# A change to a kernel

A Trainium2 kernel in raw Bass. Each change is traced through the code before it is run; then its result is given, and at the end why.

## The inputs

From the reference program:

~~~python
D_MODEL = 1024
BATCH = 1
SEQ = 1024
DEPTH = 1
CHUNK = 64
HEAD_DIM = 64
A_Q_HEADS = 8
A_KV_HEADS = 2
A_GROUP = A_Q_HEADS // A_KV_HEADS
WINDOW = 128
WIN_CHUNKS = WINDOW // CHUNK
KEY_SPAN = WIN_CHUNKS * CHUNK
B_HEADS = 4
B_V_DIM = 2 * HEAD_DIM
Q_BLOCK = 128
D_FF = 4 * D_MODEL
PLE_DIM = 256
NUM_BUCKETS = 32
MAX_DISTANCE = 128
N_BIAS_HEADS = A_Q_HEADS + B_HEADS
A_Q_W = A_Q_HEADS * HEAD_DIM
A_KV_W = A_KV_HEADS * HEAD_DIM
B_QK_W = B_HEADS * 2 * HEAD_DIM
B_V_W = B_HEADS * B_V_DIM
IN_W = A_Q_W + 2 * A_KV_W + 2 * B_QK_W + B_V_W
MIX_W = A_Q_W + B_V_W
EPS = 1e-6
kernel_name = "hybrid_swa_sink_diffattn_block"
_drawn_inputs = setup_inputs
def setup_inputs(seed: int = 0) -> dict:
    key = jax.random.key(seed)
    ks = jax.random.split(key, 20)
    f32 = jnp.float32
    nrm = lambda k, shape, s: jax.random.normal(k, shape, f32) * s
    gain = lambda k, shape: 1.0 + 0.05 * jax.random.normal(k, shape, f32)
    return {
        "x": nrm(ks[0], (BATCH, SEQ, D_MODEL), 1.0),
        "p": nrm(ks[1], (DEPTH, BATCH, SEQ, PLE_DIM), 1.0),
        "attn_norm_g": gain(ks[2], (DEPTH, D_MODEL)),
        "w_in": nrm(ks[3], (DEPTH, D_MODEL, IN_W), D_MODEL ** -0.5),
        "rel_bias": nrm(ks[4], (NUM_BUCKETS, N_BIAS_HEADS), 0.5),
        "sinks": nrm(ks[5], (DEPTH, A_Q_HEADS), 1.0),
        "lam_q1": nrm(ks[6], (DEPTH, HEAD_DIM), 0.1),
        "lam_k1": nrm(ks[7], (DEPTH, HEAD_DIM), 0.1),
        "lam_q2": nrm(ks[8], (DEPTH, HEAD_DIM), 0.1),
        "lam_k2": nrm(ks[9], (DEPTH, HEAD_DIM), 0.1),
        "subln_g": gain(ks[10], (DEPTH, B_V_DIM)),
        "w_out": nrm(ks[11], (DEPTH, MIX_W, D_MODEL), MIX_W ** -0.5),
        "mlp_norm_g": gain(ks[12], (DEPTH, D_MODEL)),
        "w_up": nrm(ks[13], (DEPTH, D_MODEL, D_FF), D_MODEL ** -0.5),
        "w_down": nrm(ks[14], (DEPTH, D_FF, D_MODEL), D_FF ** -0.5),
        "ple_norm_g": gain(ks[15], (DEPTH, D_MODEL)),
        "w_ple_gate": nrm(ks[16], (DEPTH, D_MODEL, D_MODEL), D_MODEL ** -0.5),
        "w_ple_proj": nrm(ks[17], (DEPTH, PLE_DIM, D_MODEL), PLE_DIM ** -0.5),
        "final_norm_g": gain(ks[18], (D_MODEL,)),
    }
def setup_inputs(seed=0):
    import zlib
    import numpy as np
    out = dict(_drawn_inputs(seed))
    spreads = {}
    factors = {'sinks': 8.0, 'lam_q1': 104.816, 'lam_k2': 101.248, 'ple_norm_g': 23.09, 'lam_k1': 2.943}
    for name, (base, spread) in spreads.items():
        noise = np.random.default_rng([zlib.crc32(name.encode()), seed]).standard_normal(out[name].shape)
        drawn = base * np.exp(spread * noise) if base else spread * noise
        out[name] = __import__('jax').numpy.asarray(drawn.astype(out[name].dtype))
    for name, factor in factors.items():
        out[name] = (out[name] * factor).astype(out[name].dtype)
    return out
~~~

## The kernel

This version passes the check below. Parts that the changes do not touch are left out, as marked.

~~~python
from contextlib import ExitStack
import numpy as np
import concourse.bass as bass
from concourse import mybir
ALU = mybir.AluOpType
ACT = mybir.ActivationFunctionType
F32 = mybir.dt.float32
F32R = mybir.dt.float32r
AX_X = mybir.AxisListType.X
P = 128
T = 1024
D = 1024
DT = D // P
TT = T // P
HALF = T // 2
HD = 64
A_HEADS, A_KV, B_HEADS = 8, 2, 4
FF = 4096
CHUNKS = 4
PLE = 256
EPS = 1e-6
NEG = -1e30
LAM_INIT = 0.8 - 0.6 * 1.0
NBUCKET = 32
LINE = 384
VA, KA, VB, QA, QB, KB = 0, 1, 2, 6, 10, 14
V_TILES = (VA, VB, VB + 1, VB + 2, VB + 3)
N_IN = 18
# ... lines 29 to 32 left out
N_BLOCKS = GATE0 + DT
AU = 2 * TT
ORDER = (0, 7, 1, 6, 2, 5, 3, 4)
ROUNDS = [(qb + 4) // 4 for qb in ORDER]
Y_DVE, Y_ACT = (0, 2, 3, 5, 6, 7), (1, 4)
SPLIT = 5
BEFORE = [sum(ROUNDS[:k]) for k in range(TT)]
HEAD_ROUNDS = sum(ROUNDS)
# ... lines 41 to 54 left out
def build(nc, x, p, attn_norm_g, w_in, rel_bias, sinks, lam_q1, lam_k1, lam_q2, lam_k2, subln_g, w_out,
          mlp_norm_g, w_up, w_down, ple_norm_g, w_gate, w_ple, final_norm_g, onehot, out):
    ctx = ExitStack()
    with ctx:
        base = [(nc.sbuf_base + 63) // 64 * 64]
        def area(size):
            at = base[0]
            base[0] += size
            return at
        def at(name, shape, dtype, offset):
            return nc.alloc_sbuf_tensor_at(name, shape, dtype, offset=offset)
        def sem(name):
            return ctx.enter_context(nc.semaphore(name))
        KB_ = 1024
# ... lines 69 to 92 left out
        o_b = at("o_b", [P, 2 * T], F32, a_h + 20 * KB_)
        o_n = at("o_n", [P, T], F32, a_h + 28 * KB_)
# ... lines 95 to 99 left out
        o_a = at("o_a", [P, 512], F32, a_rstd)
# ... lines 101 to 108 left out
        def small(name, n, parts=P):
            return at(name, [parts, n], F32, area((4 * n + 31) // 32 * 32))
# ... lines 111 to 118 left out
        den, den_t, rden = small("den", 8), small("den_t", 8), small("rden", 8)
# ... lines 120 to 123 left out
        rs_b = small("rs_b", 8)
        mhalf, gb = small("mhalf", 8), small("gb", 1)
        assert base[0] <= nc.sbuf_usable_end, base[0] - nc.sbuf_usable_end
        ps = ctx.enter_context(nc.psum_tensor("ps", [P, 8 * 512], F32))
        def bank(b, n=1):
            return ps[:, 512 * b:512 * (b + n)]
        def y_banks(t):
            return bank((0, 4, 2)[t % 3], 2)
        def e_at(k, t):
            return T + t * T if k % 2 else t * HALF
        def s_at(k, t):
            return (2 + 2 * t) * 512 if k % 2 else t * 512
        h_save = nc.dram_tensor("h_save", [P, DT * T], F32).ap()
        line_rows = nc.dram_tensor("line_rows", [12 * P * LINE], F32).ap()
# ... lines 138 to 140 left out
        ps_free = sem("ps_free")
# ... lines 142 to 165 left out
        a_s, a_m, a_e, a_t, a_at, a_o, a_on, a_x, a_u_ok, a_r = (
            sem("a_s"), sem("a_m"), sem("a_e"), sem("a_t"), sem("a_at"), sem("a_o"), sem("a_on"), sem("a_x"),
            sem("a_u_ok"), sem("a_r"))
# ... lines 169 to 171 left out
        b_sq, b_ss, b_mean, b_rt = sem("b_sq"), sem("b_ss"), sem("b_mean"), sem("b_rt")
        b_on, b_x, b_hi = sem("b_on"), sem("b_x"), sem("b_hi")
# ... lines 174 to 186 left out
        def kview(w):
            return w.rearrange("(k p) n -> p k n", p=P)
# ... lines 189 to 192 left out
            def raw(s):
                return w_raw[:, s * D:(s + 1) * D].rearrange("p (k m) -> p k m", m=P)
            def load(b, s, src, wait=True):
                if wait:
                    sp.wait_ge(lo_done, b - 1)
                for k in range(0, DT, 4):
                    sp.dma_start(raw(s)[:, k:k + 4, :], src[:, k:k + 4, :]).then_inc(raw_full[s], 16)
            def load_qa(b, s):
                sp.wait_ge(lo_done, b - 1)
                for g in range(2):
                    c = (4 * g + b - QA) * HD
                    sp.dma_start(raw(s)[:, :, g * HD:(g + 1) * HD], win_v[:, :, c:c + HD]).then_inc(raw_full[s], 16)
            def rows(w, n):
                return w.rearrange("(j q) -> j q", q=P) if n > 1 else w.rearrange("(j q) -> j q", j=1)
# ... lines 207 to 264 left out
            def load_pw(j, s):
                sp.dma_start(pw_raw[:, 2 * s * P:(2 * s + 2) * P].rearrange("p (k m) -> p k m", m=P),
                             wple_v[:, :, bass.ds(j * P, P)]).then_inc(pw_full[s], 16)
# ... lines 268 to 283 left out
        def _(pool):
            def split_lo(b, s):
                pool.wait_ge(hi_done, b + 1)
                nc.gpsimd.tensor_tensor(w_lo[:, s * D:(s + 1) * D], w_raw[:, s * D:(s + 1) * D],
                                        w_hi[:, s * D:(s + 1) * D].bitcast(F32), ALU.subtract).then_inc(lo_done, 1)
# ... lines 289 to 302 left out
            def root(n):
                pool.wait_ge(mean_ok, n)
                nc.gpsimd.tensor_tensor(rs8[:, :], mean[:, :], mhalf[:, :], ALU.pow).then_inc(pow_ok, 1)
            root(1)
            with pool.Fori(1, KB // 2) as i:
                for s in range(2):
                    split_lo(2 * i + s, s)
            pool.wait_ge(x_ss, TT)
            nc.gpsimd.memset(qs[:, :], 0.0).then_inc(qs_zero, 1)
            pool.wait_ge(bias_in, 12 * 16)
            ba = bias_a[:, :].rearrange("p (i k) -> p i k", k=256)
            bb = bias_b[:, :].rearrange("p (i k) -> p i k", k=256)
            nc.gpsimd.memset(bb[0:64, :, 192:256], NEG).then_inc(bias_ok, 1)
            nc.gpsimd.memset(ba[0:64, :, 0:64], NEG).then_inc(bias_ok, 1)
            nc.gpsimd.memset(ba[0:64, :, 192:256], NEG).then_inc(bias_ok, 1)
            pool.wait_ge(bias_ok, 3)
            pool.wait_ge(qs_zero, 1)
            nc.gpsimd.memset(ba[64:128, :, 0:128], NEG).then_inc(bias_ok, 1)
            pool.wait_ge(bias_ok, 4)
            pool.wait_ge(ps_free, QB)
            q3 = qkv[:, :].rearrange("p (j t) -> p j t", t=T)
            qs3 = qs[:, :].rearrange("p (j t) -> p j t", t=P)
            def stage_a(i, more=True):
                for g in range(2):
                    if more:
                        pool.wait_ge(a_s, 2 * i - 1 + g)
                        pool.wait_ge(qs_ok, 2 * i + g)
                    elif g:
                        pool.wait_ge(qs_ok, 1)
                    nc.gpsimd.tensor_copy(qs3[g * HD:(g + 1) * HD, 4 * g:4 * g + 4, :],
                                          q3[g * HD:(g + 1) * HD, QA:QA + 4, bass.ds(i * P, P)]).then_inc(qs_ok, 1)
            stage_a(0, more=False)
            pool.wait_ge(qs_ok, 2)
# ... lines 336 to 338 left out
            with pool.Fori(1, TT) as i:
                stage_a(i)
            def stage_b(hh, k, reuse=True):
                u = TT * hh + k
                if reuse:
                    pool.wait_ge(a_s, AU + 2 * (u - 4) + 2)
                for t in range(2):
                    pool.wait_ge(qs_ok, AU + 2 * u + t)
                    nc.gpsimd.tensor_copy(qs3[t * HD:(t + 1) * HD, 4 * t + k % 4, :],
                                          qkv[t * HD:(t + 1) * HD, bass.ds((QB + hh) * T + ORDER[k] * P, P)]
                                          ).then_inc(qs_ok, 1)
            def square_b(hh):
                pool.wait_ge(b_oc, TT * (hh + 1))
                nc.gpsimd.tensor_tensor(o_sq[:, :], o_b[:, bass.ds((hh % 2) * T, T)], o_b[:, bass.ds((hh % 2) * T, T)],
                                        ALU.mult).then_inc(b_sq, 1)
                pool.wait_ge(b_sq, hh + 1)
            def root_b(hh):
                pool.wait_ge(b_mean, hh + 1)
                nc.gpsimd.tensor_tensor(rs_b[:, :], ssq[:, :], mhalf[:, :], ALU.pow).then_inc(b_rt, 1)
                pool.wait_ge(b_rt, hh + 1)
            pool.wait_ge(a_s, 2 * TT)
            pool.wait_ge(ps_free, KB)
            for k in range(4):
                stage_b(0, k, reuse=False)
            for k in range(4, 8):
                stage_b(0, k)
            pool.wait_ge(qs_ok, AU + 2 * TT)
            for s in range(2):
                split_lo(OUT0 + s, s)
            with pool.Fori(0, B_HEADS - 1) as hh:
# ... lines 369 to 373 left out
                for k in range(6, 8):
                    stage_b(hh + 1, k)
            pool.wait_ge(qs_ok, AU + 2 * TT * B_HEADS)
            square_b(B_HEADS - 1)
            root_b(B_HEADS - 1)
            def square(b, j, n, clears):
                pool.wait_ge(ps_free, b + 1)
                pool.wait_ge(sq_ok, n + clears)
                hj = h[:, bass.ds(j * T, T)]
                nc.gpsimd.tensor_tensor(sqt[:, :], hj, hj, ALU.mult).then_inc(sq_t, 1)
                pool.wait_ge(sq_t, n + 1)
                nc.gpsimd.tensor_tensor(acc[:, :], acc[:, :], sqt[:, :], ALU.add).then_inc(sq_ok, 1)
            def clear_acc(stats):
                pool.wait_ge(stat, stats)
                nc.gpsimd.memset(acc[:, :], 0.0).then_inc(sq_ok, 1)
            pool.wait_ge(b_m, 2 * TT * B_HEADS)
            pool.wait_ge(a_s, AU + 2 * TT * B_HEADS)
            nc.gpsimd.memset(acc[:, :], 0.0).then_inc(sq_ok, 1)
            with pool.Fori(0, DT // 2) as i:
                for s in range(2):
                    split_lo(OUT0 + 2 * i + s + 2, s)
                    square(OUT0 + 2 * i + s, 2 * i + s, 2 * i + s, 1)
            def up(c):
                with pool.Fori(0, DT // 2) as i:
                    for s in range(2):
                        b = MLP0 + 2 * DT * c + 2 * i + s
                        split_lo(b + 2, s)
                        pool.wait_ge(ps_free, b + 1)
                        tj = temp[:, s * T:(s + 1) * T]
                        nc.gpsimd.tensor_tensor(tj, tj, tj, ALU.mult).then_inc(z_sq, 1)
            root(2)
            with pool.Fori(0, CHUNKS - 1) as c:
# ... lines 406 to 418 left out
            def split_pw_lo(j, s):
                pool.wait_ge(pw_hi, j + 1)
                w = slice(2 * s * P, (2 * s + 2) * P)
                nc.gpsimd.tensor_tensor(u_lo[:, 2 * T + 2 * s * P:2 * T + (2 * s + 2) * P], pw_raw[:, w],
                                        u_hi[:, 2 * T + 2 * s * P:2 * T + (2 * s + 2) * P].bitcast(F32),
                                        ALU.subtract).then_inc(pw_lo, 1)
# ... lines 425 to 434 left out
            for n, t in enumerate(Y_ACT):
                pool.wait_ge(y_act, n + 1)
                yt = y_out[:, t * D:(t + 1) * D]
                nc.gpsimd.tensor_tensor(yt, yt, g_fin[:, :], ALU.mult).then_inc(y_pool, 1)
        @block.scalar
        def _(act):
            def split_hi(b, s, wait=True):
                if wait:
                    act.wait_ge(blk_done, b - 1)
                act.wait_ge(raw_full[s], 16 * (b - s + 2))
                nc.scalar.copy(w_hi[:, s * D:(s + 1) * D], w_raw[:, s * D:(s + 1) * D]).then_inc(hi_done, 1)
            def take_rstd(n, bank_):
                act.wait_ge(rs_ps, n)
                nc.scalar.copy(rstd[:, :], bank(bank_, 2)).then_inc(rstd_ok, 1)
            def gain_hi(t):
                act.wait_ge(x_g, t + 1)
                s = t % 2
                nc.scalar.copy(u_hi[:, :].rearrange("p (j t) -> p j t", t=T)[:, :, t * P:(t + 1) * P],
                               temp[:, s * T:(s + 1) * T].rearrange("p (j t) -> p j t", t=P)).then_inc(x_hi, 1)
            for t in range(TT):
# ... lines 455 to 461 left out
                if 2 <= t < 4:
                    split_hi(t - 2, t - 2, wait=False)
            gain_hi(TT - 1)
            act.wait_ge(lam_p, 1)
# ... lines 466 to 471 left out
            for i, v in enumerate(V_TILES):
                act.wait_ge(v_tr, i + 1)
                nc.scalar.copy(qkv[:, v * T:(v + 1) * T], bank(4 + 2 * (i % 2), 2)).then_inc(v_cp, 1)
            split_hi(9, 1)
            with act.Fori(5, N_IN // 2) as i:
                for s in range(2):
                    split_hi(2 * i + s, s)
            def exp_a(i, g):
                act.wait_ge(a_m, 2 * i + g + 1)
                for j in range(4):
                    nc.scalar.activation(e_buf[:, g * T + j * 256:g * T + (j + 1) * 256],
                                         ps[:, g * T + j * 256:g * T + (j + 1) * 256], ACT.Exp,
                                         bias=nmax_k[:, 4 * g + j:4 * g + j + 1],
                                         accum_out=den[:, 4 * g + j:4 * g + j + 1])
                nc.scalar.activation(esink[:, 4 * g:4 * g + 4], dsink[:, 4 * g:4 * g + 4], ACT.Exp).then_inc(a_e, 1)
            def evac_a(i, g):
                act.wait_ge(a_t, 2 * i + g + 1)
                nc.scalar.copy(at_buf[:, g * T:(g + 1) * T], bank(4, 2)).then_inc(a_at, 1)
            exp_a(0, 0)
            with act.Fori(0, TT - 1) as i:
                evac_a(i, 0)
                exp_a(i, 1)
                evac_a(i, 1)
                exp_a(i + 1, 0)
            evac_a(TT - 1, 0)
            exp_a(TT - 1, 1)
            evac_a(TT - 1, 1)
            def exp_b(hh, k, t):
                n = (ORDER[k] + 1) * P
                act.wait_ge(b_m, 2 * (TT * hh + k) + t + 1)
                e, sc, s = e_at(k, t), s_at(k, t), 2 * (k % 2) + t
                nc.scalar.activation(e_buf[:, e:e + n], ps[:, sc:sc + n], ACT.Exp, bias=nmax[:, s:s + 1],
                                     accum_out=den_t[:, s:s + 1]).then_inc(a_e, 1)
            def evac_b(hh, k, r):
                n = (ORDER[k] + 1) * P
                act.wait_ge(b_t, HEAD_ROUNDS * hh + BEFORE[k] + r + 1)
                w = min(HALF, n - r * HALF)
                a = (k % 2) * HALF + r * HALF
                nc.scalar.copy(at_buf[:, a:a + w], ps[:, 6 * 512:6 * 512 + w]).then_inc(a_at, 1)
            def take_b(hh, k):
                s = 2 * (k % 4)
                act.wait_ge(b_o, TT * hh + k + 1)
                nc.scalar.activation(o_b[:, bass.ds((hh % 2) * T + ORDER[k] * P, P)], ps[:, 7 * 512:7 * 512 + P], ACT.Copy,
                                     scale=rden[:, s:s + 1]).then_inc(b_oc, 1)
            def head_hi(hh, r, bank_=7):
                act.wait_ge(b_x, 2 * hh + r + 1)
                nc.scalar.activation(u_hi[:, bass.ds((4 + hh) * T + r * HALF, HALF)], bank(bank_), ACT.Copy,
                                     scale=gb[:, 0:1]).then_inc(b_hi, 1)
            def step_b(hh, k, ahead=True, prev=None):
                h1, k1 = (hh, k + 1) if k < 7 else (hh + 1, 0)
                h2, k2 = (hh, k + 2) if k < 6 else (hh + 1, k - 6)
                evac_b(hh, k, 0)
                if prev is not None and k >= 3:
                    head_hi(prev, k - 3)
                if ahead or k < 7:
                    exp_b(h1, k1, 1)
                if ROUNDS[k] == 2:
                    evac_b(hh, k, 1)
                if ahead:
                    exp_b(h2, k2, 0)
                if k or prev is not None:
                    take_b(*((hh, k - 1) if k else (prev, TT - 1)))
# ... lines 534 to 549 left out
            def gained_hi(b, j, dst, g0, n):
                act.wait_ge(ps_free, b + 1)
                nc.scalar.activation(dst[:, bass.ds(j * T, T)], h[:, bass.ds(j * T, T)], ACT.Copy,
                                     scale=g_col[:, bass.ds(g0 + j, 1)]).then_inc(act_hi, 1)
# ... lines 554 to 557 left out
            def up_step(c, i, s):
                b = MLP0 + 2 * DT * c + 2 * i + s
                split_hi(b + 2, s)
                act.wait_ge(z_sq, DT * c + 2 * i + s + 1)
                nc.scalar.copy(u_hi[:, bass.ds((2 * i + s) * T, T)], temp[:, s * T:(s + 1) * T]).then_inc(z_hid, 1)
            def up(c, first=0):
                with act.Fori(first, DT // 2) as i:
                    for s in range(2):
                        up_step(c, i, s)
# ... lines 567 to 572 left out
            def down(c):
                with act.Fori(0, DT // 2) as i:
                    for s in range(2):
                        split_hi(MLP0 + 2 * DT * c + DT + 2 * i + s + 2, s)
# ... lines 577 to 586 left out
            def split_pw_hi(j, s, wait=True):
                if wait:
                    act.wait_ge(ple_done, j - 1)
                act.wait_ge(pw_full[s], 8 * (j - s + 2))
                nc.scalar.copy(u_hi[:, 2 * T + 2 * s * P:2 * T + (2 * s + 2) * P],
                               pw_raw[:, 2 * s * P:(2 * s + 2) * P]).then_inc(pw_hi, 1)
# ... lines 593 to 599 left out
            def sigmoid(n, s):
                act.wait_ge(gt_r, n + 1)
                tj = temp[:, s * T:(s + 1) * T]
                nc.scalar.activation(tj, tj, ACT.Sigmoid).then_inc(gt_s, 1)
# ... lines 604 to 620 left out
        def _(pe):
            def passes(wh, wl, xh, xl, k, pair, first, last):
                o = [bank(pair + i) for i in range(2)]
                x0 = [slice(k * T + i * HALF, k * T + (i + 1) * HALF) for i in range(2)]
                for n, (w, xx) in enumerate(((wh, xh), (wh, xl), (wl, xh))):
                    for i in range(2):
                        mm = nc.tensor.matmul(o[i], w, xx[:, x0[i]], start=(first and n == 0), stop=(last and n == 2))
                return mm
            def wblock(b, s, xh, xl, ready=None, base_=0, free=True, pair=None, hooks=None):
                pair = 2 * s if pair is None else pair
                pe.wait_ge(lo_done, b + 1)
                if free:
                    pe.wait_ge(ps_free, b - 1)
                for k in range(DT):
                    if hooks and k in hooks:
                        hooks[k]()
                    if ready is not None:
                        pe.wait_ge(ready, base_ + k + 1)
                    w0 = s * D + k * P
                    mm = passes(w_hi[:, w0:w0 + P], w_lo[:, w0:w0 + P], xh, xl, k, pair, k == 0, k == DT - 1)
                mm.then_inc(blk_done, 1)
            def half_block(s, half, ks):
                for k in ks:
                    w0 = s * D + k * P
                    wh, wl = w_hi[:, w0:w0 + P], w_lo[:, w0:w0 + P]
                    x0 = slice(k * T + half * HALF, k * T + (half + 1) * HALF)
                    for n, (w, xx) in enumerate(((wh, u_hi), (wh, u_lo), (wl, u_hi))):
                        mm = nc.tensor.matmul(bank(2 * s + half), w, xx[:, x0], start=(k == 0 and n == 0),
                                              stop=(k == DT - 1 and n == 2))
                return mm
            def spread(n, bank_):
                pe.wait_ge(diag_ok, n)
                for i in range(2):
                    mm = nc.tensor.matmul(bank(bank_ + i), ones[:, :], diag[:, i * HALF:(i + 1) * HALF],
                                          start=True, stop=True)
                mm.then_inc(rs_ps, 1)
# ... lines 657 to 659 left out
            def turn(t):
                pe.wait_ge(x_in[t], 16)
                if t >= 2:
                    pe.wait_ge(x_h, t - 1)
                pair = 4 + 2 * (t % 2)
                if t == 1:
                    pe.wait_ge(g_ok, 1)
                for j in range(DT):
                    mm = nc.tensor.transpose(ps[:, pair * 512 + j * P:pair * 512 + (j + 1) * P],
                                             x_raw[:, t * D + j * P:t * D + (j + 1) * P], ident[:, :])
                mm.then_inc(x_tr, 1)
# ... lines 671 to 687 left out
            def four_lines(n):
                for i in range(4 * n, 4 * n + 4):
                    pe.wait_ge(hw_ok, i + 1)
                    if n:
                        pe.wait_ge(ln_sb, i - 3)
                    o = (4 + i % 4) * 512
                    nc.tensor.matmul(ps[:, o:o + LINE], ones[0:NBUCKET, :], hotw[:, (i % 4) * LINE:(i % 4 + 1) * LINE],
                                     start=True, stop=True).then_inc(ln_ps, 1)
            def turn_v(i):
                v = V_TILES[i]
                if i == 0:
                    pe.wait_ge(ln_sb, 12)
                    pe.wait_ge(ps_free, VB + 4)
                if i >= 2:
                    pe.wait_ge(v_cp, i - 1)
                for t in range(TT):
                    o = (4 + 2 * (i % 2)) * 512 + t * P
                    mm = nc.tensor.transpose(ps[:, o:o + P], qkv[:, v * T + t * P:v * T + (t + 1) * P], ident[:, :])
                mm.then_inc(v_tr, 1)
# ... lines 707 to 712 left out
            with pe.Fori(4, N_IN // 2 - 1) as i:
                for s in range(2):
                    wblock(2 * i + s, s, u_hi, u_lo)
            def score_a(i, g, k0):
                pe.wait_ge(qs_ok, 2 * i + g + 1)
                if not isinstance(i, int) or i > 0:
                    pe.wait_ge(a_e, 2 * (i - 1) + g + 1)
                for j in range(4):
                    mm = nc.tensor.matmul(ps[:, g * T + j * 256:g * T + (j + 1) * 256],
                                          qs[:, (4 * g + j) * P:(4 * g + j + 1) * P],
                                          qkv[:, bass.ds(KA * T + k0, 256)], start=True, stop=True)
                mm.then_inc(a_s, 1)
            def trans_a(i, g):
                pe.wait_ge(a_e, 2 * i + g + 1)
                if not (isinstance(i, int) and i == 0 and g == 0):
                    pe.wait_ge(a_at, 2 * i + g)
                for j in range(4):
                    for kt in range(2):
                        o = 4 * 512 + (2 * j + kt) * P
                        e = g * T + j * 256 + kt * P
                        mm = nc.tensor.transpose(ps[:, o:o + P], e_buf[:, e:e + P], ident[:, :])
                mm.then_inc(a_t, 1)
            def pv_a(i, g, k0):
                pe.wait_ge(a_at, 2 * i + g + 1)
                if g == 0 and isinstance(i, int) and i == 0:
                    pe.wait_ge(ps_free, N_IN)
                elif g == 0:
                    pe.wait_ge(a_on, i)
                for j in range(4):
                    for kt in range(2):
                        o = 6 * 512 + (4 * g + j) * HD
                        mm = nc.tensor.matmul(ps[:, o:o + HD], at_buf[:, g * T + (2 * j + kt) * P:g * T + (2 * j + kt + 1) * P],
                                              qkv[:, bass.ds(VA * T + k0 + kt * P + g * HD, HD)],
                                              start=(kt == 0), stop=(kt == 1))
                mm.then_inc(a_o, 1)
            def out_a(i):
                pe.wait_ge(a_on, i + 1)
                for j in range(4):
                    mm = nc.tensor.transpose(ps[:, 7 * 512 + j * P:7 * 512 + (j + 1) * P],
                                             o_a[:, j * P:(j + 1) * P], ident[:, :])
                mm.then_inc(a_x, 1)
            def tile_a(i, k0, k1, prev=True, ahead=True, filler=None):
                for g in range(2):
                    if ahead:
                        score_a(i + 1, g, k1)
                    else:
                        score_b(0, 0, g)
                    trans_a(i, g)
                    if prev and g == 0:
                        out_a(i - 1)
                    pv_a(i, g, k0)
            def score_b(hh, k, t):
                u = TT * hh + k
                n = (ORDER[k] + 1) * P
                pe.wait_ge(qs_ok, AU + 2 * u + t + 1)
                if isinstance(hh, int) and hh == 0 and k < 2:
                    pe.wait_ge(a_e, 2 * TT - 1 + k)
                    if k:
                        pe.wait_ge(a_at, 2 * TT)
                else:
                    pe.wait_ge(a_e, AU + 2 * (u - 2) + t + 1)
                for c in range(0, n, HALF):
                    w = min(HALF, n - c)
                    q0, s0 = (4 * t + k % 4) * P, s_at(k, t) + c
                    mm = nc.tensor.matmul(ps[:, s0:s0 + w], qs[:, q0:q0 + P],
                                          qkv[:, bass.ds((KB + hh) * T + c, w)], start=True, stop=True)
                mm.then_inc(a_s, 1)
            def trans_b(hh, k, r):
                pe.wait_ge(b_a, TT * hh + k + 1)
                pe.wait_ge(a_at, AU + HEAD_ROUNDS * hh + BEFORE[k] + r)
                for n in range(4 * r, min(4 * r + 4, ORDER[k] + 1)):
                    o, e = 6 * 512 + (n - 4 * r) * P, e_at(k, 0) + n * P
                    mm = nc.tensor.transpose(ps[:, o:o + P], e_buf[:, e:e + P], ident[:, :])
                mm.then_inc(b_t, 1)
            def pv_b(hh, k):
                u = TT * hh + k
                pe.wait_ge(a_at, AU + HEAD_ROUNDS * hh + BEFORE[k] + ROUNDS[k])
                if not (isinstance(hh, int) and u == 0):
                    pe.wait_ge(b_oc, u)
                for n in range(ORDER[k] + 1):
                    a = (k % 2) * HALF + n * P
                    mm = nc.tensor.matmul(ps[:, 7 * 512:7 * 512 + P], at_buf[:, a:a + P],
                                          qkv[:, bass.ds((VB + hh) * T + n * P, P)], start=(n == 0),
                                          stop=(n == ORDER[k]))
                mm.then_inc(b_o, 1)
            def out_b(hh, r, bank_=7):
                pe.wait_ge(b_on, hh + 1)
                for n in range(4):
                    mm = nc.tensor.transpose(ps[:, bank_ * 512 + n * P:bank_ * 512 + (n + 1) * P],
                                             o_n[:, (4 * r + n) * P:(4 * r + n + 1) * P], ident[:, :])
                mm.then_inc(b_x, 1)
            def step_b(hh, k, ahead=True, prev=None):
                h2, k2 = (hh, k + 2) if k < 6 else (hh + 1, k - 6)
                if ahead:
                    score_b(h2, k2, 0)
                trans_b(hh, k, 0)
                if prev is not None and k >= 3:
                    pe.wait_ge(b_oc, TT * hh + k - 1)
                    out_b(prev, k - 3)
                if ahead:
                    score_b(h2, k2, 1)
                if ROUNDS[k] == 2:
                    trans_b(hh, k, 1)
                if prev is not None and k >= 3:
                    pe.wait_ge(a_u_ok, TT + 2 * prev + k - 2)
                if k or prev is not None:
                    pv_b(*((hh, k - 1) if k else (prev, TT - 1)))
            def first_scores():
                pe.wait_ge(ps_free, N_IN - 2)
                score_a(0, 0, 0)
                score_a(0, 1, 0)
            pe.wait_ge(v_cp, len(V_TILES))
            wblock(N_IN - 2, 0, u_hi, u_lo, pair=4, hooks={2: first_scores})
            wblock(N_IN - 1, 1, u_hi, u_lo, pair=6)
            pe.wait_ge(ps_free, N_IN - 1)
            tile_a(0, 0, 0, prev=False)
            with pe.Fori(1, TT - 1) as i:
                tile_a(i, (i - 1) * P, i * P)
            tile_a(TT - 1, (TT - 2) * P, None, ahead=False)
            out_a(TT - 1)
            for t in range(2):
                score_b(0, 1, t)
            pe.wait_ge(a_u_ok, TT)
            for k in range(SPLIT):
                step_b(0, k)
            with pe.Fori(0, B_HEADS - 1) as hh:
                for k in range(SPLIT, TT):
                    step_b(hh, k)
# ... lines 841 to 845 left out
            def last_head():
                pe.wait_ge(b_oc, TT * B_HEADS)
                out_b(B_HEADS - 1, 0)
                pe.wait_ge(a_at, AU + HEAD_ROUNDS * B_HEADS)
                out_b(B_HEADS - 1, 1, 6)
            pe.wait_ge(a_u_ok, TT + 2 * B_HEADS - 2)
            pe.wait_ge(a_e, AU + 2 * TT * B_HEADS)
            wblock(OUT0, 0, u_hi, u_lo,
                   hooks={5: last_head, 7: lambda: pe.wait_ge(a_u_ok, TT + 2 * B_HEADS)})
            wblock(OUT0 + 1, 1, u_hi, u_lo)
            with pe.Fori(1, DT // 2) as i:
                for s in range(2):
                    wblock(OUT0 + 2 * i + s, s, u_hi, u_lo)
            def sums(n, bank_, last=None):
                pe.wait_ge(sq_ok, (DT + 1) * n - (last is not None))
                for t in range(TT):
                    o = bank_ * 512 + t
                    mm = nc.tensor.matmul(ps[:, o:o + 1], acc[:, t * P:(t + 1) * P], ones[:, 0:1], start=True,
                                          stop=last is None)
                    if last is not None:
                        mm = nc.tensor.matmul(ps[:, o:o + 1], last[:, t * P:(t + 1) * P], ones[:, 0:1], start=False,
                                              stop=True)
                mm.then_inc(stat, 1)
            def up(c, first=0):
                with pe.Fori(first, DT // 2) as i:
                    for s in range(2):
                        wblock(MLP0 + 2 * DT * c + 2 * i + s, s, z_hi, z_lo)
            def down(c):
                with pe.Fori(0, DT // 2) as i:
                    for s in range(2):
                        wblock(MLP0 + 2 * DT * c + DT + 2 * i + s, s, u_hi, u_lo, z_ok, DT * c)
# ... lines 877 to 881 left out
            with pe.Fori(1, CHUNKS) as c:
                up(c)
                down(c)
            def ple(j, s, free=True):
                pe.wait_ge(pw_lo, j + 1)
                if free:
                    pe.wait_ge(ps_free, GATE0 + j - 1)
                for k in range(2):
                    w0 = 2 * T + (2 * s + k) * P
                    mm = passes(u_hi[:, w0:w0 + P], u_lo[:, w0:w0 + P], u_hi, u_lo, k, 4 + 2 * s, k == 0, k == 1)
                mm.then_inc(ple_done, 1)
            def turn_ple(k):
                for t in range(TT):
                    o = (4 + 2 * k) * 512 + t * P
                    mm = nc.tensor.transpose(ps[:, o:o + P], p_raw[:, t * PLE + k * P:t * PLE + (k + 1) * P],
                                             ident[:, :])
                mm.then_inc(ple_tr, 1)
            def turn_second():
                pe.wait_ge(rstd_ok, 3)
                turn_ple(1)
# ... lines 902 to 914 left out
            def turn_y(t, js):
                o = (0, 4, 2)[t % 3] * 512
                for j in js:
                    mm = nc.tensor.transpose(ps[:, o + j * P:o + (j + 1) * P],
                                             h[:, j * T + t * P:j * T + (t + 1) * P], ident[:, :])
                return mm
# ... lines 921 to 937 left out
        def _(dve):
# ... lines 939 to 966 left out
            def hot_row(i):
                o = 0 if i < A_HEADS else LINE
                nc.vector.tensor_scalar(hotw[:, (i % 4) * LINE:(i % 4 + 1) * LINE], hot[:, o:o + LINE],
                                        relb[:, i:i + 1], None, ALU.mult).then_inc(hw_ok, 1)
            for i in range(4):
                hot_row(i)
            def mean_square(n, sums_):
                nc.vector.tensor_scalar(mean[:, :], sums_, 1.0 / D, EPS, ALU.mult, ALU.add).then_inc(mean_ok, 1)
            def diagonals(n):
                dve.wait_ge(pow_ok, n)
                nc.vector.tensor_tensor(diag[:, :].rearrange("p (t q) -> p t q", q=P),
                                        ident[:, :].unsqueeze(1).to_broadcast([P, TT, P]),
                                        rs8[:, :].unsqueeze(2).to_broadcast([P, TT, P]), ALU.mult).then_inc(diag_ok, 1)
            dve.wait_ge(x_ss, TT)
            mean_square(1, ssq[:, :])
            diagonals(1)
            dve.wait_ge(rstd_ok, 1)
            def project(b, s, scale, pair=None):
                dve.wait_ge(blk_done, b + 1)
                nc.vector.scalar_tensor_tensor(out=qkv[:, bass.ds(b * T, T)], in0=bank(2 * s if pair is None else pair, 2), scalar=scale,
                                               in1=rstd[:, :], op0=ALU.mult, op1=ALU.mult).then_inc(ps_free, 1)
            project(0, 0, 1.0)
            project(1, 1, 1.0)
            for i in range(12):
                dve.wait_ge(ln_ps, i + 1)
                nc.vector.tensor_copy(lines[:, i * LINE:(i + 1) * LINE],
                                      ps[:, (4 + i % 4) * 512:(4 + i % 4) * 512 + LINE]).then_inc(ln_sb, 1)
                if i + 4 < 12:
                    hot_row(i + 4)
# ... lines 996 to 1008 left out
            dve.wait_ge(bias_ok, 4)
            def soft_a(i, g, n, first=False):
                dve.wait_ge(a_s, 2 * i + g + 1)
                sc = ps[:, g * T:(g + 1) * T].rearrange("p (j k) -> p j k", k=256)
# ... lines 1013 to 1020 left out
                dve.wait_ge(a_r, n + 1)
                nc.vector.tensor_reduce(kmax[:, c], sc, AX_X, ALU.max, negate=True).then_inc(a_r, 1)
                dve.wait_ge(a_r, n + 2)
                nc.vector.tensor_tensor(nmax_k[:, c], kmax[:, c], nsink[:, c], ALU.min).then_inc(a_r, 1)
                dve.wait_ge(a_r, n + 3)
                nc.vector.tensor_tensor(dsink[:, c], sink[:, c], nmax_k[:, c], ALU.add).then_inc(a_m, 1)
            def den_a(i, g, n):
                c = slice(4 * g, 4 * g + 4)
                dve.wait_ge(a_e, 2 * i + g + 1)
                nc.vector.tensor_tensor(den_t[:, c], den[:, c], esink[:, c], ALU.add).then_inc(a_r, 1)
                dve.wait_ge(a_r, n + 1)
                nc.vector.reciprocal(rden[:, c], den_t[:, c]).then_inc(a_r, 1)
            def norm_a(i, n):
                dve.wait_ge(a_o, 2 * i + 2)
                dve.wait_ge(a_r, n)
                nc.vector.tensor_tensor(o_a[:, :].rearrange("p (j d) -> p j d", d=HD),
                                        bank(6).rearrange("p (j d) -> p j d", d=HD),
                                        rden[:, :].unsqueeze(2).to_broadcast([P, A_HEADS, HD]), ALU.mult).then_inc(a_on, 1)
            def split_a(i):
                dve.wait_ge(a_x, i + 1)
                hi = u_hi[:, 0:4 * T].rearrange("p (j t) -> p j t", t=T)[:, :, bass.ds(i * P, P)]
                lo = u_lo[:, 0:4 * T].rearrange("p (j t) -> p j t", t=T)[:, :, bass.ds(i * P, P)]
                o = bank(7).rearrange("p (j t) -> p j t", t=P)
                nc.vector.tensor_copy(hi, o).then_inc(a_uh, 1)
                dve.wait_ge(a_uh, i + 1)
                nc.vector.tensor_tensor(lo, o, hi.bitcast(F32), ALU.subtract).then_inc(a_u_ok, 1)
            soft_a(0, 0, 0, True)
# ... lines 1048 to 1050 left out
            def tile_a(i, n, split=True, more=True):
                for g in range(2):
                    den_a(i, g, n)
                    n = n + 2
                    if more:
                        soft_a(i + 1, g, n)
                        n = n + 3
                    else:
                        soft_b(0, 0, g)
                    if split and g == 0:
                        split_a(i - 1)
                norm_a(i, n)
            def soft_b(hh, k, t):
                u = TT * hh + k
                n = (ORDER[k] + 1) * P
                w = min(n, 2 * P)
                s0 = s_at(k, t)
                dve.wait_ge(a_s, AU + 2 * u + t + 1)
                near = ps[:, s0 + n - w:s0 + n]
                nc.vector.tensor_tensor(near, near, bias_b[:, bass.ds(hh * 256 + 256 - w, w)], ALU.add).then_inc(b_r, 1)
                dve.wait_ge(b_r, 2 * u + t + 1)
                m = 2 * (k % 2) + t
                nc.vector.tensor_reduce(nmax[:, m:m + 1], ps[:, s0:s0 + n], AX_X, ALU.max, negate=True).then_inc(b_m, 1)
            def mix_b(hh, k):
                u = TT * hh + k
                n = (ORDER[k] + 1) * P
                s, r = 2 * (k % 2), 2 * (k % 4)
                dve.wait_ge(a_e, AU + 2 * u + 2)
                if not (isinstance(hh, int) and hh == 0 and k < 4):
                    dve.wait_ge(b_oc, u - 3)
                nc.vector.reciprocal(rden[:, r:r + 2], den_t[:, s:s + 2]).then_inc(b_rd, 1)
                dve.wait_ge(b_rd, u + 1)
                nc.vector.scalar_tensor_tensor(out=coef[:, :], in0=rden[:, r + 1:r + 2], scalar=den_t[:, s:s + 1],
                                               in1=nlam[:, :], op0=ALU.mult, op1=ALU.mult).then_inc(b_c, 1)
                e1 = e_buf[:, e_at(k, 0):e_at(k, 0) + n]
                e2 = e_buf[:, e_at(k, 1):e_at(k, 1) + n]
                dve.wait_ge(b_c, u + 1)
                nc.vector.scalar_tensor_tensor(out=e1, in0=e2, scalar=coef[:, 0:1], in1=e1, op0=ALU.mult,
                                               op1=ALU.add).then_inc(b_a, 1)
            def head_mean(hh):
                dve.wait_ge(b_sq, hh + 1)
                nc.vector.tensor_reduce(mean_b[:, :], o_sq[:, :].rearrange("p (q e) -> p q e", e=P), AX_X,
                                        ALU.add).then_inc(b_ss, 1)
                dve.wait_ge(b_ss, hh + 1)
                nc.vector.tensor_scalar(ssq[:, :], mean_b[:, :], 1.0 / P, EPS, ALU.mult, ALU.add).then_inc(b_mean, 1)
            def head_norm(hh):
                dve.wait_ge(b_rt, hh + 1)
                nc.vector.tensor_tensor(o_n[:, :].rearrange("p (q e) -> p q e", e=P),
                                        o_b[:, bass.ds((hh % 2) * T, T)].rearrange("p (q e) -> p q e", e=P),
                                        rs_b[:, :].unsqueeze(2).to_broadcast([P, TT, P]), ALU.mult).then_inc(b_on, 1)
            def head_lo(hh, r, bank_=7):
                dve.wait_ge(b_hi, 2 * hh + r + 1)
                cols = bass.ds((4 + hh) * T + r * HALF, HALF)
                nc.vector.scalar_tensor_tensor(out=u_lo[:, cols], in0=bank(bank_), scalar=gb[:, 0:1],
                                               in1=u_hi[:, cols].bitcast(F32), op0=ALU.mult,
                                               op1=ALU.subtract).then_inc(a_u_ok, 1)
            def step_b(hh, k, ahead=True, prev=None):
                h2, k2 = (hh, k + 2) if k < 6 else (hh + 1, k - 6)
                h1, k1 = (hh, k + 1) if k < 7 else (hh + 1, 0)
                if k < 7 or ahead:
                    soft_b(h1, k1, 1)
                if prev is not None and k >= 3:
                    head_lo(prev, k - 3)
                if ahead:
                    soft_b(h2, k2, 0)
                if k < 7 or ahead:
                    mix_b(h1, k1)
                if prev is not None and k == 1:
                    head_mean(prev)
                if prev is not None and k == 2:
                    head_norm(prev)
            tile_a(0, 6, split=False)
            with dve.Fori(1, TT - 1) as i:
                tile_a(i, 6 + 10 * i)
            tile_a(TT - 1, 6 + 10 * (TT - 1), more=False)
            split_a(TT - 1)
            soft_b(0, 1, 0)
            dve.wait_ge(vch, 4)
            mix_b(0, 0)
            for k in range(SPLIT):
                step_b(0, k)
            with dve.Fori(0, B_HEADS - 1) as hh:
                for k in range(SPLIT, TT):
                    step_b(hh, k)
                for k in range(SPLIT):
                    step_b(hh + 1, k, prev=hh)
            for k in range(SPLIT, TT):
                step_b(B_HEADS - 1, k, ahead=k < 6)
            head_mean(B_HEADS - 1)
            head_norm(B_HEADS - 1)
            for r in range(2):
                head_lo(B_HEADS - 1, r, 7 - r)
            def residual(b, j, s):
                dve.wait_ge(blk_done, b + 1)
                hj = h[:, bass.ds(j * T, T)]
                nc.vector.tensor_tensor(hj, bank(2 * s, 2), hj, ALU.add).then_inc(ps_free, 1)
            def gained_lo(j, g0, n):
                dve.wait_ge(act_hi, n + 1)
                nc.vector.scalar_tensor_tensor(out=z_lo[:, bass.ds(j * T, T)], in0=h[:, bass.ds(j * T, T)],
                                               scalar=g_col[:, bass.ds(g0 + j, 1)],
                                               in1=z_hi[:, bass.ds(j * T, T)].bitcast(F32), op0=ALU.mult,
                                               op1=ALU.subtract).then_inc(act_ok, 1)
# ... lines 1153 to 1161 left out
            def token_norm(n, bank_):
                dve.wait_ge(stat, n - 1)
                mean_square(n, ps[:, bank_ * 512:bank_ * 512 + TT])
                diagonals(n)
                dve.wait_ge(rstd_ok, n)
            token_norm(2, 5)
            def up(c):
                with dve.Fori(0, DT // 2) as i:
                    for s in range(2):
                        j = 2 * i + s
                        tj = temp[:, s * T:(s + 1) * T]
                        dve.wait_ge(blk_done, MLP0 + 2 * DT * c + j + 1)
                        nc.vector.scalar_tensor_tensor(out=tj, in0=bank(2 * s, 2), scalar=0.0, in1=rstd[:, :],
                                                       op0=ALU.max, op1=ALU.mult).then_inc(ps_free, 1)
                        dve.wait_ge(z_hid, DT * c + j + 1)
                        nc.vector.tensor_tensor(u_lo[:, bass.ds(j * T, T)], tj, u_hi[:, bass.ds(j * T, T)].bitcast(F32),
                                                ALU.subtract).then_inc(z_ok, 1)
# ... lines 1179 to 1193 left out
            with dve.Fori(0, DT // 2) as i:
                for s in range(2):
# ... lines 1196 to 1198 left out
                    dve.wait_ge(blk_done, GATE0 + j + 1)
                    nc.vector.tensor_tensor(tj, bank(2 * s, 2), rstd[:, :], ALU.mult).then_inc(gt_r, 1)
                    dve.wait_ge(gt_s, j + 1)
                    dve.wait_ge(ple_done, j + 1)
# ... lines 1203 to 1217 left out
INPUTS = ["x", "p", "attn_norm_g", "w_in", "rel_bias", "sinks", "lam_q1", "lam_k1", "lam_q2", "lam_k2", "subln_g",
          "w_out", "mlp_norm_g", "w_up", "w_down", "ple_norm_g", "w_ple_gate", "w_ple_proj", "final_norm_g"]
def kernel(**inputs):
# ... lines 1221 to 1224 left out
    def give(name, a):
        arrays[name] = a
        args.append(nc.dram_tensor(name, a.shape, mybir.dt.from_np(a.dtype), kind="ExternalInput").ap())
# ... lines 1228 to 1233 left out
    args.append(nc.dram_tensor("out_0", (1, T, D), F32, kind="ExternalOutput").ap())
# ... lines 1235 to 1238 left out
~~~

## The check

Each version is built for the chip and then run in the instruction-level simulator with its race detector on. The run must end, and the outputs must be finite and agree with the reference within bounds. A version can fail by a data race, a semaphore race, a deadlock, NaN or inf, wrong values, a read of memory that it has not written, or a refusal by the build. The simulator fills memory that was never written with NaN and refuses most reads of bytes that still belong to an earlier tile.

## Change 1, to the kernel above

~~~diff
--- before.py
+++ after.py
@@ -356,6 +356,10 @@
                 pool.wait_ge(b_mean, hh + 1)
                 nc.gpsimd.tensor_tensor(rs_b[:, :], ssq[:, :], mhalf[:, :], ALU.pow).then_inc(b_rt, 1)
                 pool.wait_ge(b_rt, hh + 1)
+                nc.gpsimd.tensor_tensor(o_n[:, :].rearrange("p (q e) -> p q e", e=P),
+                                        o_b[:, bass.ds((hh % 2) * T, T)].rearrange("p (q e) -> p q e", e=P),
+                                        rs_b[:, :].unsqueeze(2).to_broadcast([P, TT, P]), ALU.mult).then_inc(b_on, 1)
+                pool.wait_ge(b_on, hh + 1)
             pool.wait_ge(a_s, 2 * TT)
             pool.wait_ge(ps_free, KB)
             for k in range(4):
@@ -489,12 +493,12 @@
                 nc.scalar.copy(at_buf[:, g * T:(g + 1) * T], bank(4, 2)).then_inc(a_at, 1)
             exp_a(0, 0)
             with act.Fori(0, TT - 1) as i:
+                exp_a(i, 1)
                 evac_a(i, 0)
-                exp_a(i, 1)
+                exp_a(i + 1, 0)
                 evac_a(i, 1)
-                exp_a(i + 1, 0)
+            exp_a(TT - 1, 1)
             evac_a(TT - 1, 0)
-            exp_a(TT - 1, 1)
             evac_a(TT - 1, 1)
             def exp_b(hh, k, t):
                 n = (ORDER[k] + 1) * P
@@ -734,10 +738,10 @@
                 mm.then_inc(a_t, 1)
             def pv_a(i, g, k0):
                 pe.wait_ge(a_at, 2 * i + g + 1)
-                if g == 0 and isinstance(i, int) and i == 0:
+                if isinstance(i, int) and i == 0:
                     pe.wait_ge(ps_free, N_IN)
-                elif g == 0:
-                    pe.wait_ge(a_on, i)
+                else:
+                    pe.wait_ge(a_on, 2 * i + g - 1)
                 for j in range(4):
                     for kt in range(2):
                         o = 6 * 512 + (4 * g + j) * HD
@@ -746,21 +750,24 @@
                                               start=(kt == 0), stop=(kt == 1))
                 mm.then_inc(a_o, 1)
             def out_a(i):
-                pe.wait_ge(a_on, i + 1)
+                pe.wait_ge(a_on, 2 * i + 2)
                 for j in range(4):
                     mm = nc.tensor.transpose(ps[:, 7 * 512 + j * P:7 * 512 + (j + 1) * P],
                                              o_a[:, j * P:(j + 1) * P], ident[:, :])
                 mm.then_inc(a_x, 1)
-            def tile_a(i, k0, k1, prev=True, ahead=True, filler=None):
+            def tile_a(i, km, k0, k1, prev=True, ahead=True):
                 for g in range(2):
                     if ahead:
                         score_a(i + 1, g, k1)
                     else:
                         score_b(0, 0, g)
                     trans_a(i, g)
-                    if prev and g == 0:
-                        out_a(i - 1)
-                    pv_a(i, g, k0)
+                    if g == 1:
+                        if prev:
+                            out_a(i - 1)
+                        pv_a(i, 0, k0)
+                    elif prev:
+                        pv_a(i - 1, 1, km)
             def score_b(hh, k, t):
                 u = TT * hh + k
                 n = (ORDER[k] + 1) * P
@@ -825,10 +832,12 @@
             wblock(N_IN - 2, 0, u_hi, u_lo, pair=4, hooks={2: first_scores})
             wblock(N_IN - 1, 1, u_hi, u_lo, pair=6)
             pe.wait_ge(ps_free, N_IN - 1)
-            tile_a(0, 0, 0, prev=False)
-            with pe.Fori(1, TT - 1) as i:
-                tile_a(i, (i - 1) * P, i * P)
-            tile_a(TT - 1, (TT - 2) * P, None, ahead=False)
+            tile_a(0, None, 0, 0, prev=False)
+            tile_a(1, 0, 0, P)
+            with pe.Fori(2, TT - 1) as i:
+                tile_a(i, (i - 2) * P, (i - 1) * P, i * P)
+            tile_a(TT - 1, (TT - 3) * P, (TT - 2) * P, None, ahead=False)
+            pv_a(TT - 1, 1, (TT - 2) * P)
             out_a(TT - 1)
             for t in range(2):
                 score_b(0, 1, t)
@@ -1030,12 +1039,13 @@
                 nc.vector.tensor_tensor(den_t[:, c], den[:, c], esink[:, c], ALU.add).then_inc(a_r, 1)
                 dve.wait_ge(a_r, n + 1)
                 nc.vector.reciprocal(rden[:, c], den_t[:, c]).then_inc(a_r, 1)
-            def norm_a(i, n):
-                dve.wait_ge(a_o, 2 * i + 2)
+            def norm_a(i, g, n):
+                dve.wait_ge(a_o, 2 * i + g + 1)
                 dve.wait_ge(a_r, n)
-                nc.vector.tensor_tensor(o_a[:, :].rearrange("p (j d) -> p j d", d=HD),
-                                        bank(6).rearrange("p (j d) -> p j d", d=HD),
-                                        rden[:, :].unsqueeze(2).to_broadcast([P, A_HEADS, HD]), ALU.mult).then_inc(a_on, 1)
+                nc.vector.tensor_tensor(o_a[:, g * 256:(g + 1) * 256].rearrange("p (j d) -> p j d", d=HD),
+                                        ps[:, 6 * 512 + g * 256:6 * 512 + (g + 1) * 256].rearrange("p (j d) -> p j d", d=HD),
+                                        rden[:, 4 * g:4 * g + 4].unsqueeze(2).to_broadcast([P, 4, HD]),
+                                        ALU.mult).then_inc(a_on, 1)
             def split_a(i):
                 dve.wait_ge(a_x, i + 1)
                 hi = u_hi[:, 0:4 * T].rearrange("p (j t) -> p j t", t=T)[:, :, bass.ds(i * P, P)]
@@ -1057,9 +1067,13 @@
                         n = n + 3
                     else:
                         soft_b(0, 0, g)
-                    if split and g == 0:
-                        split_a(i - 1)
-                norm_a(i, n)
+                    if g == 0 and split:
+                        norm_a(i - 1, 1, n)
+                    if g == 1:
+                        if split:
+                            split_a(i - 1)
+                        norm_a(i, 0, n)
+                return n
             def soft_b(hh, k, t):
                 u = TT * hh + k
                 n = (ORDER[k] + 1) * P
@@ -1093,11 +1107,6 @@
                                         ALU.add).then_inc(b_ss, 1)
                 dve.wait_ge(b_ss, hh + 1)
                 nc.vector.tensor_scalar(ssq[:, :], mean_b[:, :], 1.0 / P, EPS, ALU.mult, ALU.add).then_inc(b_mean, 1)
-            def head_norm(hh):
-                dve.wait_ge(b_rt, hh + 1)
-                nc.vector.tensor_tensor(o_n[:, :].rearrange("p (q e) -> p q e", e=P),
-                                        o_b[:, bass.ds((hh % 2) * T, T)].rearrange("p (q e) -> p q e", e=P),
-                                        rs_b[:, :].unsqueeze(2).to_broadcast([P, TT, P]), ALU.mult).then_inc(b_on, 1)
             def head_lo(hh, r, bank_=7):
                 dve.wait_ge(b_hi, 2 * hh + r + 1)
                 cols = bass.ds((4 + hh) * T + r * HALF, HALF)
@@ -1117,12 +1126,11 @@
                     mix_b(h1, k1)
                 if prev is not None and k == 1:
                     head_mean(prev)
-                if prev is not None and k == 2:
-                    head_norm(prev)
             tile_a(0, 6, split=False)
             with dve.Fori(1, TT - 1) as i:
                 tile_a(i, 6 + 10 * i)
-            tile_a(TT - 1, 6 + 10 * (TT - 1), more=False)
+            n = tile_a(TT - 1, 6 + 10 * (TT - 1), more=False)
+            norm_a(TT - 1, 1, n)
             split_a(TT - 1)
             soft_b(0, 1, 0)
             dve.wait_ge(vch, 4)
@@ -1137,7 +1145,6 @@
             for k in range(SPLIT, TT):
                 step_b(B_HEADS - 1, k, ahead=k < 6)
             head_mean(B_HEADS - 1)
-            head_norm(B_HEADS - 1)
             for r in range(2):
                 head_lo(B_HEADS - 1, r, 7 - r)
             def residual(b, j, s):
~~~

### Trace

1. The hunks.
- Pool `root_b`: gains the multiply `o_n = o_b * rs_b`, with `.then_inc(b_on, 1)` and `pool.wait_ge(b_on, hh + 1)`.
- ACT loop: the order becomes `exp_a(i, 1)`, `evac_a(i, 0)`, `exp_a(i + 1, 0)`, `evac_a(i, 1)`; touches `e_buf`, `den`, `esink`, `at_buf`, banks 0-5.
- PE `pv_a`: waits `a_on >= 2i+g-1`; `out_a` waits `a_on >= 2i+2`.
- PE `tile_a`: `pv_a(i-1, 1)` moves to g=0 of tile i, `out_a(i-1)` and `pv_a(i, 0)` to g=1; tile 1 is peeled and a tail `pv_a(7, 1)` added.
- DVE `norm_a`: split per g; half of bank 6, half of `o_a`, `rden[:, 4g:4g+4]`; `a_on` counts two per tile.
- DVE `tile_a`: `norm_a(i-1, 1)` at g=0; `split_a(i-1)` and `norm_a(i, 0)` at g=1.
- DVE `head_norm` and its calls removed; tail `norm_a(7, 1, n)` added.

2. Numbering. Let m = 2i+g. Then `a_s`, `a_m`, `a_e`, `a_t`, `a_at`, `a_o` and now `a_on` each reach m+1 when item m is done. The streams are:
- PE: score0, score1, then score2, trans0, score3, trans1, pv0, score4, trans2, pv1, score5, trans3, out(0), pv2, and so on.
- ACT: exp0, exp1, evac0, exp2, evac1, exp3, evac2, up to exp15, evac14, evac15.
- DVE, after soft0 and soft1 in partly omitted lines: den0, soft2, den1, soft3, norm0, den2, soft4, norm1, den3, soft5, split(0), norm2, and so on.

3. Does `exp(m+2)` overwrite `e_buf` before `trans(m)` has read it? Both use `e_buf[:, g*T : (g+1)*T]`. On ACT, evac(m) stands before exp(m+2): evac0 precedes exp2, and evac1 precedes exp3. `evac_a` waits `a_t >= m+1`, which is the increment of trans(m). That wait orders the overwrite after the read.

4. Does `exp(m+2)` overwrite `den` and `esink` before `den_a(m)` reads them? exp(m+2) waits `a_m >= m+3`, the last increment of soft(m+2). On DVE, `den_a(m)` comes first and waits `a_r >= n+1` on its own add before the reciprocal. The add is therefore complete before soft(m+2) starts.

5. Deadlock on the new orders?
- exp1 needs soft1, which needs score1 from `first_scores`.
- evac0 needs trans0. PE first runs score2, waiting `a_e >= 1`, then trans0, also waiting `a_e >= 1`.
- norm0 waits `a_o >= 1` (pv0). pv0 comes after trans1, which needs `a_e >= 2` and `a_at >= 1`, and pv0 needs `a_at >= 1`.
- score4 waits `a_e >= 3` (exp2, needing soft2, already issued).
- pv1, called as `pv_a(0, 1)` with Python i=0, waits `ps_free` and `a_at >= 2`.
- pv2 waits `a_on >= 1` (norm0). out(0) waits `a_on >= 2` (norm1, needing pv1, earlier on PE).
- split(0) waits `a_x >= 1`, after den3 and soft5; score5 and exp3 precede out(0) in dependence.

Every wait is met by an earlier item, so the first trips form no cycle.

6. Bank 6, PE write against DVE read. `pv_a` writes `o = 6*512 + (4g+j)*HD`, columns 0-255 for g=0 and 256-511 for g=1. `norm_a` reads the matching half over all 128 partitions. Both halves lie in one 512-column bank. pv(m) waits `a_on >= 2i+g-1 = m-1`, which is norm(m-2), the earlier reader of the same half. That closes the same-address hazard. The question is whether norm(m-1), reading the other half, is ordered against pv(m).
- m=1: pv1 waits only `ps_free >= N_IN` and `a_at >= 2`. Before it stand trans2 (`a_e >= 3`, so soft2) and score4 (`a_e >= 3`, plus `qs_ok`). norm0 follows soft3 on DVE. evac1 precedes exp3 on ACT, so `a_at >= 2` carries only soft2. No wait of pv1 reaches norm0, and of PE's counts norm0 waits only for `a_o >= 1`. The two are unordered.
- m=2: out(0) waits `a_on >= 2` just before pv2, so norm1 is done. Even m is closed this way.
- m=3 (`pv_a(1, 1)`): waits `a_on >= 2` and follows trans4 (`a_e >= 5`, soft4). norm2 comes after soft5 and split(0) on DVE. It is unordered again.
- m=15: the tail pv15 waits `a_on >= 14` (norm13), while norm14 raises it to 15. Unordered.

The Trainium skill, "PSUM — Partial Sum Buffer", states that two engines on one bank × quadrant collide even on disjoint columns, and that guarding must go by bank. Before the change, `norm_a` waited for both halves and pv at g=0 waited for it. Now every odd pv writes bank 6 with no order against a DVE read of bank 6.

7. `rden` in `norm_a(i-1, 1)`. It reads `rden[:, 4:8]`, written by den(i-1, 1). den(i, 1) comes later in the DVE stream, behind an `a_e` wait, so the values read are the right ones. The count n after den and soft is 11+10i at g=0, which the preceding soft reaches. In tile 7, with `more=False`, n runs 76, 78, 80; the tail waits `a_r >= 80`, the reciprocal of den15. Is den(i, 1)'s reciprocal ordered after this read? It writes `rden[:, 4:8]` after waiting on its own add, a DVE instruction later than the read in a FIFO queue, so that wait also covers the read, issued two instructions before the reciprocal.

8. `o_a`. norm(i, 0) writes columns 0-255, which out(i-1) reads. `split_a(i-1)` waits `a_x >= i` just before it. norm(i, 1) comes later still. Both are ordered after out(i-1). Bank 7: out(i-1) overwrites what split(i-2) read; it waits `a_on >= 2i`, norm(i-1, 1), which follows split(i-2) on DVE. For out(7), `a_on >= 16` follows split(6).

9. `at_buf` and banks 4-5. evac(m+2) overwrites what pv(m) reads. It waits `a_t >= m+3`; on PE pv(m) follows trans(m+1) and precedes trans(m+2), as pv0 precedes trans2 and pv1 precedes trans3. trans(m) still waits `a_at >= m` for banks 4-5. The key offsets match: pv(0, 1) gets km=0, pv(1, 1) gets (2-2)P = 0, and pv(7, 1) gets 6P, as `k0` was before.

10. The moved head norm. All operands are in SBUF, so GpSimd may run it. `rs_b` is read after `pool.wait_ge(b_rt, hh + 1)`, and `o_b` after the `b_oc` wait in `square_b`. `out_b(hh-1)` reads `o_n` earlier; `root_b(hh)` waits `b_mean >= hh+1`, and head_mean(hh) follows head_lo(hh-1), which needs `b_hi` and thus `b_x`. The call of `root_b` inside the Pool loop (lines 369-373) is left out, as are parts of `soft_a`. `take_b(hh+2)` reuses the `o_b` half after head_hi(hh), which chains through `b_x` to `b_on`.

11. Weighing. Counts, values and cycles close on the printed lines. The fault found is step 6: pv1 writes bank 6 columns 256-511 with no semaphore against norm0 reading columns 0-255, and this lack of order holds on every schedule from tile 0 and recurs at every odd m. The forecast is a PSUM bank conflict, reported as a data race.

Verdict before the run: it fails with a data race (chance of passing: 17 in 100).

### Result

The version failed with a data race.

~~~text
PsumBankConflict: PSUM bank conflict (core 0): PE WRITE(ps) and the earlier DVE READ(ps) both use PSUM bank 6, partitions 0-31, and nothing orders them: the earlier instruction is DVE instruction #91 and engine PE is only synchronized with DVE instructions through #84.
Prior Instruction I-5175 : DVE TensorTensor wait:S[a_r]>=16 out=[dt.float32@o_a_73_set:[[512, 128], [1, 256]]] in=[dt.float32@ps_set+3072:[[4096, 128], [1, 256]], dt.float32@rden_97_set:[[8, 128], [1, 4], [0, 64]]] op=AluOpType.mult  update:S[a_on]++1
Current Instruction I-2841 :  PE Matmult wait:S[ps_free]>=18 out=[dt.float32@ps_set+3328:[[4096, 128], [1, 64]]] in=[dt.float32@qkv_58_set+64:[[18432, 128], [1, 64]], dt.float32@at_buf_65_set+1024:[[2048, 128], [1, 128]]] start_tensor_calc=True stop_tensor_calc=False tile_size=(128, 128) tile_position=(0, 0) 
~~~

## Trying a fix

Step 6 found this: PE's `ps_free` >= 18 write at `ps`+3328 is `pv_a(0, 1)`; DVE #91 is `norm_a(0, 0)`, while PE knows DVE only through #84. Every odd item lacks that order. `pv_a` must wait for the preceding norm, `a_on >= 2 * i + g`, except at the first item.

~~~diff
--- before.py
+++ after.py
@@ -739,8 +739,8 @@
             def pv_a(i, g, k0):
                 pe.wait_ge(a_at, 2 * i + g + 1)
-                if isinstance(i, int) and i == 0:
+                if g == 0 and isinstance(i, int) and i == 0:
                     pe.wait_ge(ps_free, N_IN)
                 else:
-                    pe.wait_ge(a_on, 2 * i + g - 1)
+                    pe.wait_ge(a_on, 2 * i + g)
                 for j in range(4):
                     for kt in range(2):
~~~

Item m = 2i+g now writes bank 6 only after norm(m-1) has read it. The new risk is a deadlock: norm0 needs pv0 and soft3, whose score3 precedes pv1 on PE; norm2 needs soft5, split(0) and pv2, all fed before pv3; the tail's norm14 needs out(6) and `score_b(0, 0, 1)`, both earlier. No cycle appears. The left-out Pool loop and loads around the moved head norm remain the main doubt. Chance of passing: 86 in 100.

The patched version passed the check.

The run confirms that `a_on >= 2 * i + g` clears the reported conflict, and that the counts end without deadlock in the simulator; the patched version was not run on a chip. The patch cures the fault. It gives up overlap between an odd `pv_a` and the preceding `norm_a`, which one shared bank cannot allow. The moved head norm stays on Pool and passed along with the rest, without a run of its own.

## Why change 1 failed

The deciding rule is in the Trainium skill, "PSUM — Partial Sum Buffer": two engines on one bank × quadrant must be ordered, even at disjoint columns. Before the change, `norm_a` waited `a_o >= 2 * i + 2`, and `pv_a` at g=0 waited `a_on >= i`, so the bank changed hands whole. By that page, a chip would raise `PSUM_COLLISION` if the accesses overlap, and colliding reads mostly return wrong data.

The trace in hindsight. Step 6 decided it: its m=1 case is the pair in the message. The recurrence at m=3 and m=15 follows from the printed waits; no run shows it alone. Step 2 rested on left-out lines around `soft_a`, and step 10 on the left-out `root_b` call in the Pool loop. The patched version keeps the head norm on Pool and passes, which agrees with step 10 in the simulator.

To carry over. When a PSUM read is split into parts of one bank so that matmuls and reads interleave, check that each matmul is ordered, by its own wait or through a chain of waits, before or after every access of another engine to any part of that bank and quadrant, not only to the same columns. Include peeled first trips that take a different wait branch.
